# A change to a kernel

A Trainium2 kernel in Tile. Each change is traced through the code before it is run; then its result is given, and at the end why.

## The inputs

From the reference program:

~~~python
D_MODEL = 2048
BATCH = 1
SEQ = 256
DEPTH = 1
D_CONV = D_MODEL // 2
CONV_GROUPS = 8
CONV_WIDTH = 3
GLA_HEADS = 4
D_GLA_V = D_MODEL // 2
D_GLA_K = D_GLA_V // 2
HEAD_K = D_GLA_K // GLA_HEADS
HEAD_V = D_GLA_V // GLA_HEADS
GATE_RANK = 16
GATE_TAU = 16.0
CHUNK = 64
D_FF = 4 * D_MODEL
LN_EPS = 1e-5
RMS_EPS = 1e-6
DN_ALPHA = (2.0 * DEPTH) ** 0.25
DN_BETA = (8.0 * DEPTH) ** -0.25
PROJ_SIZES = (D_CONV, D_CONV, D_CONV, D_GLA_K, D_GLA_K, D_GLA_V, D_GLA_V, GATE_RANK)
D_IN_PROJ = sum(PROJ_SIZES)
PROJ_SPLITS = tuple(int(s) for s in np.cumsum(PROJ_SIZES)[:-1])
kernel_name = "hymba_conv_gla_deepnorm_block"
_first_inputs = setup_inputs
_narrow_inputs = setup_inputs
~~~

The reference program's inputs, by name, type and shape:

~~~text
x: float32 [1, 256, 2048]
w_in: float32 [1, 2048, 6160]
conv_w: float32 [1, 3, 1024]
conv_norm_g: float32 [1, 1024]
w_gate_up: float32 [1, 16, 512]
gate_bias: float32 [1, 512]
gla_norm_g: float32 [1, 1024]
w_out: float32 [1, 2048, 2048]
ln1_g: float32 [1, 2048]
ln1_b: float32 [1, 2048]
w_ff_up: float32 [1, 2048, 8192]
w_ff_down: float32 [1, 8192, 2048]
ln2_g: float32 [1, 2048]
ln2_b: float32 [1, 2048]
~~~

## The kernel

This version passes the check below.

~~~python
import math
from contextlib import ExitStack
import concourse.bass as bass
import concourse.tile as tile
from concourse import mybir
from concourse.masks import make_identity
from concourse._compat import with_exitstack
F32 = mybir.dt.float32
F32R = mybir.dt.float32r
U32 = mybir.dt.uint32
AF = mybir.ActivationFunctionType
ALU = mybir.AluOpType
AX = mybir.AxisListType
PSUM = bass.MemoryType.PSUM
DRAM = bass.MemoryType.DRAM
P = 128
D = 2048
SEQ = 256
NT = SEQ // P
DFF = 8192
NB = 512
KT = D // P
HEADS = 4
HK = 128
HV = 256
CHUNK = 64
RANK = 16
TAU = 16.0
LN_EPS = 1e-5
RMS_EPS = 1e-6
ALPHA = 2.0 ** 0.25
KC = 2
RAWK = 4
GROUP = 1024
LAG = 5
HL = 8
WARM = 10
C_B, C_C, C_U, C_Q, C_K, C_V, C_R, C_Z = 0, 1024, 2048, 3072, 3584, 4096, 5120, 6144
C_END = C_Z + RANK
@with_exitstack
def hymba_block(ctx, tc, x, w_in, conv_w, conv_g, w_gate, gate_b, gla_g, w_out,
                ln1_g, ln1_b, w_up, w_down, ln2_g, ln2_b, out):
    nc = tc.nc
    const = ctx.enter_context(tc.tile_pool(name="const", bufs=1))
    rawp = ctx.enter_context(tc.tile_pool(name="rawp", bufs=3))
    hlp = ctx.enter_context(tc.tile_pool(name="hlp", bufs=HL))
    tp8 = ctx.enter_context(tc.tile_pool(name="tp8", bufs=8))
    accp = ctx.enter_context(tc.tile_pool(name="accp", bufs=5, space=PSUM))
    miscp = ctx.enter_context(tc.tile_pool(name="miscp", bufs=3, space=PSUM))
    dramp = ctx.enter_context(tc.tile_pool(name="dramp", bufs=1, space=DRAM))
    ident = const.tile([P, P], F32, name="ident")
    make_identity(nc, ident)
    eps_ln = const.tile([P, 1], F32, name="eps_ln")
    nc.vector.memset(eps_ln, LN_EPS)
    eps_rms = const.tile([P, 1], F32, name="eps_rms")
    nc.vector.memset(eps_rms, RMS_EPS)
    one_b = const.tile([P, 1], F32, name="one_b")
    nc.vector.memset(one_b, 1.0)
    def acc_tile(name):
        return accp.tile([P, NB], F32, tag="acc", name=name)
    def misc_tile(name):
        return miscp.tile([P, NB], F32, tag="misc", name=name)
    warm_in = const.tile([P, P], F32, name="warm_in")
    nc.vector.memset(warm_in, 0.0)
    warm = misc_tile("warm")
    for i in range(WARM):
        nc.tensor.matmul(warm[:, :P], warm_in, warm_in, start=True, stop=True)
    def split(hi, lo, src):
        nc.scalar.copy(hi, src)
        nc.vector.tensor_sub(lo, src, hi.bitcast(F32))
    def weight_chunks(w, kts, segs, name, piece=RAWK):
        wv = w.rearrange("(kt p) n -> p kt n", p=P)
        raw = None
        ncol = sum(n for _, n in segs)
        for i in range(0, len(kts), KC):
            if i % RAWK == 0:
                raw = rawp.tile([P, RAWK, NB], F32, tag="raw", name=f"raw_{name}_{i}")
            j = i % RAWK
            if j % piece == 0:
                at = 0
                for c0, n in segs:
                    nc.sync.dma_start(raw[:, j:j + piece, at:at + n], wv[:, kts[i]:kts[i] + piece, c0:c0 + n])
                    at += n
            hi = hlp.tile([P, KC, NB], F32R, tag="hi", name=f"hi_{name}_{i}")
            lo = hlp.tile([P, KC, NB], F32R, tag="lo", name=f"lo_{name}_{i}")
            split(hi[:, :, :ncol], lo[:, :, :ncol], raw[:, j:j + KC, :ncol])
            yield kts[i:i + KC], hi, lo
    def products(ps, c0, ncol, chunk, lhs, first, last):
        cols = slice(c0, c0 + ncol)
        kts, whi, wlo = chunk
        for j, kt in enumerate(kts):
            ah, al = lhs(kt)
            f = first and j == 0
            e = last and j == len(kts) - 1
            nc.tensor.matmul(ps[:, :ncol], ah, whi[:, j, cols], start=f, stop=False)
            nc.tensor.matmul(ps[:, :ncol], ah, wlo[:, j, cols], start=False, stop=False)
            nc.tensor.matmul(ps[:, :ncol], al, whi[:, j, cols], start=False, stop=e)
    class Lagged:
        def __init__(self, lag):
            self.lag, self.late = lag, []
        def add(self, fn):
            fn(0)
            self.late.append(fn)
            if len(self.late) > self.lag:
                self.late.pop(0)(1)
        def flush(self):
            while self.late:
                self.late.pop(0)(1)
    def project(lagged, w, kts, segs, lhs, done, name, ps=None, first=True, last=True,
                piece=RAWK, before=None):
        ps = {} if ps is None else ps
        n = len(kts) // KC
        ncol = sum(c for _, c in segs)
        for i, chunk in enumerate(weight_chunks(w, kts, segs, name, piece)):
            if before is not None:
                before(i)
            def work(t, i=i, chunk=chunk):
                if t not in ps:
                    ps[t] = acc_tile(f"ps_{name}_{t}")
                products(ps[t], 0, ncol, chunk, lambda kt: lhs(kt, t), first and i == 0, last and i == n - 1)
                if i == n - 1 and last:
                    done(t, ps[t])
            lagged.add(work)
        return ps
    def transposed(src, hi, lo, name):
        pt = misc_tile(f"pt_{name}")
        for j in range(4):
            nc.tensor.transpose(pt[:, j * P:(j + 1) * P], src[:, j * P:(j + 1) * P], ident)
        split(hi, lo, pt.rearrange("p (a b) -> p a b", a=4))
    def inv_sqrt(pool, ms, eps_t, eps, n, name):
        s = pool.tile([P, n], F32, tag=f"is_s{n}", name=f"s_{name}")
        nc.scalar.activation(s, ms, AF.Sqrt, bias=eps_t)
        r = pool.tile([P, n], F32, tag=f"is_r{n}", name=f"r_{name}")
        nc.vector.reciprocal(r, s)
        q = pool.tile([P, n], F32, tag=f"is_q{n}", name=f"q_{name}")
        nc.vector.tensor_mul(q, r, r)
        nc.vector.scalar_tensor_tensor(q, ms, eps, q, op0=ALU.add, op1=ALU.mult)
        nc.vector.tensor_scalar(q, q, -0.5, 1.5, op0=ALU.mult, op1=ALU.add)
        nc.vector.tensor_mul(r, r, q)
        return r
    def row(v, n0, n):
        return v[n0:n0 + n].rearrange("(o n) -> o n", o=1).broadcast_to([P, n])
    def t8_pair(name):
        return [tp8.tile([P, 8, SEQ], F32R, tag="t8", name=f"{name}_{s}") for s in ("hi", "lo")]
    def put(src, pair, j, t, name):
        transposed(src, pair[0][:, 4 * j:4 * j + 4, t * P:(t + 1) * P],
                   pair[1][:, 4 * j:4 * j + 4, t * P:(t + 1) * P], name)
    def part(pairs, kt, t):
        hi, lo = pairs[kt // 8]
        return hi[:, kt % 8, t * P:(t + 1) * P], lo[:, kt % 8, t * P:(t + 1) * P]
    mixT = {}
    with ExitStack() as p1:
        keep = p1.enter_context(tc.tile_pool(name="keep", bufs=1))
        tmp = p1.enter_context(tc.tile_pool(name="tmp", bufs=1))
        cv = p1.enter_context(tc.tile_pool(name="cv", bufs=2))
        sm = p1.enter_context(tc.tile_pool(name="sm", bufs=2))
        xT = [t8_pair(f"xT{i}") for i in range(2)]
        xr = [tp8.tile([P, D], F32, tag="t8", name=f"xr_{t}") for t in range(NT)]
        def load_x(t, half):
            cols = slice(half * D // 2, (half + 1) * D // 2)
            nc.sync.dma_start(xr[t][:, cols], x[t * P:(t + 1) * P, cols])
            for j in range(2):
                c = 2 * half + j
                put(xr[t][:, c * NB:(c + 1) * NB], xT[half], j, t, f"x{t}{c}")
        def x_ahead(i):
            if i == 0:
                load_x(0, 0)
                load_x(1, 0)
            elif i in (2, 3):
                load_x(i - 2, 1)
        def xlhs(kt, t):
            return part(xT, kt, t)
        ones = tmp.tile([P, P], F32, tag="msk", name="ones")
        nc.gpsimd.memset(ones, 1.0 / TAU)
        cum = keep.tile([P, P], F32, name="cum")
        nc.gpsimd.affine_select(cum, ones, pattern=[[1, P]], compare_op=ALU.is_ge, fill=0.0, base=0, channel_multiplier=-1)
        nc.vector.memset(cum[0:CHUNK, CHUNK:P], 0.0)
        rest = keep.tile([P, P], F32, name="rest")
        nc.gpsimd.affine_select(rest, ones, pattern=[[-1, P]], compare_op=ALU.is_gt, fill=0.0, base=0, channel_multiplier=1)
        nc.vector.memset(rest[CHUNK:P, 0:CHUNK], 0.0)
        halves = keep.tile([P, 2], F32, name="halves")
        nc.vector.memset(halves, 0.0)
        nc.vector.memset(halves[0:CHUNK, 0:1], 1.0 / TAU)
        nc.vector.memset(halves[CHUNK:P, 1:2], 1.0 / TAU)
        sT = keep.tile([P, HEADS, P], F32, name="sT")
        nc.vector.memset(sT, 0.0)
        wgu = keep.tile([RANK + 1, HEADS * HK], F32, name="wgu")
        nc.scalar.dma_start(wgu[0:RANK, :], w_gate)
        nc.scalar.dma_start(wgu[RANK:RANK + 1, :], gate_b.rearrange("(o n) -> o n", o=1))
        zlT = keep.tile([RANK + 1, SEQ], F32, name="zlT")
        nc.vector.memset(zlT, 1.0)
        qk = [keep.tile([P, 2, HEADS * HK], F32, name=f"qk_{t}") for t in range(NT)]
        vs = [keep.tile([P, HEADS, HV], F32, name=f"v_{t}") for t in range(NT)]
        las = [keep.tile([P, HEADS * HK], F32, name=f"la_{t}") for t in range(NT)]
        lag0 = Lagged(0)
        def block(segs, done, name, **kw):
            project(lag0, w_in, list(range(KT)), segs, xlhs, done, name, **kw)
        def flat(a):
            return a.rearrange("p a b -> p (a b)")
        def gates(t, zl_ps):
            zl = sm.tile([P, RANK], F32, tag="zl", name=f"zl_{t}")
            nc.vector.tensor_copy(zl, zl_ps)
            pz = misc_tile(f"pz_{t}")
            nc.tensor.transpose(pz[0:RANK, 0:P], zl, ident)
            nc.vector.tensor_copy(zlT[0:RANK, t * P:(t + 1) * P], pz[0:RANK, 0:P])
            z = misc_tile(f"z_{t}")
            nc.tensor.matmul(z, zlT[:, t * P:(t + 1) * P], wgu, start=True, stop=True)
            e = las[t]
            nc.scalar.activation(e, z, AF.Abs)
            nc.scalar.activation(e, e, AF.Exp, scale=-1.0)
            nc.scalar.activation(e, e, AF.Ln, bias=one_b)
            nc.vector.scalar_tensor_tensor(las[t], z, 0.0, e, op0=ALU.min, op1=ALU.subtract)
        sources = [(C_Q, NB), (C_K, NB), (C_Z, RANK), (C_V, 2 * NB)]
        total = sum(n for _, n in sources)
        widths = [412, 412, 412, 414, 414]
        assert sum(widths) == total
        at = 0
        for i, width in enumerate(widths):
            segs, pieces, pos = [], [], 0
            for what, (c0, n) in enumerate(sources):
                lo_c, hi_c = max(at, pos), min(at + width, pos + n)
                if lo_c < hi_c:
                    segs.append((c0 + lo_c - pos, hi_c - lo_c))
                    pieces.append((what, lo_c - pos, lo_c - at, hi_c - lo_c))
                pos += n
            def done(t, ps, pieces=pieces):
                for what, d0, p0, n in pieces:
                    src = ps[:, p0:p0 + n]
                    if what == 2:
                        gates(t, src)
                    elif what == 3:
                        nc.scalar.copy(flat(vs[t])[:, d0:d0 + n], src)
                    else:
                        nc.scalar.copy(qk[t][:, what, d0:d0 + n], src)
            if i == 0:
                block(segs, done, f"p{i}", piece=KC, before=x_ahead)
            else:
                block(segs, done, f"p{i}")
            at += width
        states = tp8.tile([P, 2, HEADS, HV], F32, tag="t8", name="states")
        state, n_states = [None], [0]
        def gla_scores(t):
            ex = tp8.tile([P, 4, NB], F32, tag="t8", name=f"ex_{t}")
            bc = misc_tile(f"bc_{t}")
            nc.tensor.matmul(bc, cum, las[t], start=True, stop=True)
            e1, e2, e3, sq = (ex[:, i, :] for i in range(4))
            nc.scalar.activation(e1, bc, AF.Exp)
            nc.scalar.activation(e2, bc, AF.Exp, scale=-1.0)
            be = misc_tile(f"be_{t}")
            nc.tensor.matmul(be, rest, las[t], start=True, stop=True)
            nc.scalar.activation(e3, be, AF.Exp)
            pd = misc_tile(f"pd_{t}")
            for h in range(HEADS):
                nc.tensor.matmul(pd[:, 2 * h:2 * h + 2], las[t][:, h * HK:(h + 1) * HK], halves, start=True, stop=True)
            dec = sm.tile([P, HEADS, 2], F32, tag="dec", name=f"dec_{t}")
            nc.scalar.activation(flat(dec), pd[:, 0:2 * HEADS], AF.Exp)
            nc.vector.scalar_tensor_tensor(e1, qk[t][:, 0, :], HK ** -0.5, e1, op0=ALU.mult, op1=ALU.mult)
            nc.vector.tensor_mul(e2, qk[t][:, 1, :], e2)
            nc.vector.tensor_mul(e3, qk[t][:, 1, :], e3)
            qT = tmp.tile([P, HEADS, P], F32, tag="qT", name=f"qT_{t}")
            kT = tmp.tile([P, HEADS, P], F32, tag="kT", name=f"kT_{t}")
            for s, dst in ((e1, qT), (e2, kT)):
                pt = misc_tile(f"pqk_{t}")
                for h in range(HEADS):
                    nc.tensor.transpose(pt[:, h * P:(h + 1) * P], s[:, h * HK:(h + 1) * HK], ident)
                nc.scalar.copy(flat(dst), pt)
            pss = misc_tile(f"pss_{t}")
            for h in range(HEADS):
                nc.tensor.matmul(pss[:, h * P:(h + 1) * P], kT[:, h, :], qT[:, h, :], start=True, stop=True)
            for h in range(HEADS):
                nc.vector.copy_predicated(sT[:, h, :], cum.bitcast(U32), pss[:, h * P:(h + 1) * P])
            return qT, e3, dec, sq
        def gla_out(t, qT, ke, dec, sq):
            before = []
            for c in range(2):
                before.append(state[0])
                if t == NT - 1 and c == 1:
                    continue
                new = states[:, n_states[0] % 2]
                n_states[0] += 1
                rows = slice(c * CHUNK, (c + 1) * CHUNK)
                for hp in range(HEADS // 2):
                    pdl = misc_tile(f"pdl_{t}_{c}_{hp}")
                    for j in range(2):
                        h = 2 * hp + j
                        nc.tensor.matmul(pdl[:, j * HV:(j + 1) * HV], ke[rows, h * HK:(h + 1) * HK],
                                         vs[t][rows, h, :], start=True, stop=True)
                        if state[0] is None:
                            nc.vector.tensor_copy(new[:, h, :], pdl[:, j * HV:(j + 1) * HV])
                        else:
                            nc.vector.scalar_tensor_tensor(new[:, h, :], state[0][:, h, :], dec[:, h, c:c + 1],
                                                           pdl[:, j * HV:(j + 1) * HV], op0=ALU.mult, op1=ALU.add)
                state[0] = new
            o = flat(qk[t])
            ss = sm.tile([P, HEADS], F32, tag="ss", name=f"ss_{t}")
            for hp in range(HEADS // 2):
                po = misc_tile(f"po_{t}_{hp}")
                for j in range(2):
                    h = 2 * hp + j
                    cols = slice(j * HV, (j + 1) * HV)
                    nc.tensor.matmul(po[:, cols], sT[:, h, :], vs[t][:, h, :], start=True, stop=False,
                                     skip_group_check=True)
                    for c in range(2):
                        if before[c] is not None:
                            rows = slice(c * CHUNK, (c + 1) * CHUNK)
                            nc.tensor.matmul(po[rows, cols], qT[:, h, rows], before[c][:, h, :],
                                             start=False, stop=True, skip_group_check=True)
                nc.vector.tensor_copy(o[:, hp * NB:(hp + 1) * NB], po)
            for h in range(HEADS):
                nc.scalar.activation(sq[:, 0:HV], o[:, h * HV:(h + 1) * HV], AF.Square, accum_out=ss[:, h:h + 1])
            nc.vector.tensor_scalar(ss, ss, 1.0 / HV, None, op0=ALU.mult)
            rstd = inv_sqrt(sm, ss, eps_rms, RMS_EPS, HEADS, f"gla_{t}")
            for h in range(HEADS):
                cols = slice(h * HV, (h + 1) * HV)
                nc.vector.tensor_scalar(o[:, cols], o[:, cols], rstd[:, h:h + 1], None, op0=ALU.mult)
        for t in range(NT):
            gla_out(t, *gla_scores(t))
        pad = dramp.tile([2, SEQ + 2, NB], F32, name="pad")
        zrow = sm.tile([2, NB], F32, tag="zrow", name="zrow", bufs=1)
        nc.vector.memset(zrow, 0.0)
        for j in range(2):
            nc.scalar.dma_start(pad[j, 0:2, :], zrow)
        def conv_block(j):
            c_sb, h_sb = {}, {}
            cw = [cv.tile([P, NB], F32, tag=f"cw{i}", name=f"cw_{j}_{i}", bufs=1) for i in range(3)]
            for i in range(3):
                nc.sync.dma_start(cw[i], row(conv_w[i], j * NB, NB))
            cg = cv.tile([P, NB], F32, tag="cg", name=f"cg_{j}", bufs=1)
            nc.sync.dma_start(cg, row(conv_g, j * NB, NB))
            def done_c(t, ps):
                c_sb[t] = cv.tile([P, NB], F32, tag="c", name=f"c_{j}_{t}")
                nc.scalar.copy(c_sb[t], ps)
            def done_u(t, ps):
                y = c_sb[t]
                h0 = cv.tile([P, NB], F32, tag="h0", name=f"h0_{j}_{t}", bufs=1)
                h1 = cv.tile([P, NB], F32, tag="h1", name=f"h1_{j}_{t}", bufs=1)
                h2 = cv.tile([P, NB], F32, tag="h2", name=f"h2_{j}_{t}", bufs=1)
                nc.vector.tensor_mul(h0, ps, y)
                nc.scalar.dma_start(pad[j, 2 + t * P:2 + (t + 1) * P, :], h0)
                nc.scalar.dma_start(h1, pad[j, 1 + t * P:1 + (t + 1) * P, :])
                nc.scalar.dma_start(h2, pad[j, t * P:(t + 1) * P, :])
                nc.vector.tensor_mul(y, h0, cw[2])
                nc.vector.tensor_mul(h1, h1, cw[1])
                nc.vector.tensor_add(y, y, h1)
                nc.vector.tensor_mul(h2, h2, cw[0])
                nc.vector.tensor_add(y, y, h2)
            def done_b(t, ps):
                y = c_sb[t]
                nc.vector.tensor_mul(y, ps, y)
                sq = cv.tile([P, NB], F32, tag="h0", name=f"csq_{j}_{t}", bufs=1)
                nc.scalar.activation(sq, y, AF.Square)
                ss = sm.tile([P, 4], F32, tag="css", name=f"css_{j}_{t}")
                nc.vector.tensor_reduce(ss, sq.rearrange("p (g c) -> p g c", g=4), axis=AX.X, op=ALU.add)
                nc.vector.tensor_scalar(ss, ss, 1.0 / P, None, op0=ALU.mult)
                rstd = inv_sqrt(sm, ss, eps_rms, RMS_EPS, 4, f"cv_{j}_{t}")
                for g in range(4):
                    cols = slice(g * P, (g + 1) * P)
                    nc.vector.scalar_tensor_tensor(y[:, cols], y[:, cols], rstd[:, g:g + 1], cg[:, cols],
                                                   op0=ALU.mult, op1=ALU.mult)
                put(y, mixT["conv"], j, t, f"c{j}{t}")
            return done_c, done_u, done_b
        for j in range(2):
            dc, du, db = conv_block(j)
            block([(C_C + j * NB, NB)], dc, f"c{j}")
            block([(C_U + j * NB, NB)], du, f"u{j}")
            if j == 0:
                mixT["conv"] = t8_pair("mixT_conv")
            block([(C_B + j * NB, NB)], db, f"b{j}")
        mixT["gla"] = t8_pair("mixT_gla")
        for j in range(2):
            gg = cv.tile([P, NB], F32, tag="cg", name=f"gg_{j}", bufs=1)
            nc.sync.dma_start(gg, row(gla_g, j * NB, NB))
            def done_r(t, ps, j=j, gg=gg):
                r = cv.tile([P, NB], F32, tag=f"cw{t}", name=f"r_{j}_{t}", bufs=1)
                nc.scalar.activation(r, ps, AF.Silu)
                nc.vector.tensor_mul(r, r, gg)
                y = flat(qk[t])[:, j * NB:(j + 1) * NB]
                nc.vector.tensor_mul(r, r, y)
                put(r, mixT["gla"], j, t, f"g{j}{t}")
            block([(C_R + j * NB, NB)], done_r, f"r{j}")
    with ExitStack() as p2:
        yp = p2.enter_context(tc.tile_pool(name="yp", bufs=1))
        gbp = p2.enter_context(tc.tile_pool(name="gbp", bufs=1))
        ht = p2.enter_context(tc.tile_pool(name="ht", bufs=2))
        sm2 = p2.enter_context(tc.tile_pool(name="sm2", bufs=2))
        ys = []
        for t in range(NT):
            y = yp.tile([P, D], F32, name=f"y_{t}")
            nc.scalar.dma_start(y, x[t * P:(t + 1) * P, :])
            ys.append(y)
        x1T = []
        def gains(g, b, name):
            gt = gbp.tile([P, D], F32, tag="g", name=f"g_{name}")
            bt = gbp.tile([P, D], F32, tag="b", name=f"b_{name}")
            nc.scalar.dma_start(gt, row(g, 0, D))
            nc.scalar.dma_start(bt, row(b, 0, D))
            return gt, bt
        def layer_norm(t, stats, gt, bt, name, done, shared=False):
            y = ys[t]
            mv = sm2.tile([P, 2], F32, tag="mv", name=f"mv_{name}_{t}")
            nc.vector.bn_aggr(mv, stats)
            rstd = inv_sqrt(sm2, mv[:, 1:2], eps_ln, LN_EPS, 1, f"{name}_{t}")
            for b in range(D // NB):
                cols = slice(b * NB, (b + 1) * NB)
                if shared and b == 0:
                    shift = sm2.tile([P, 1], F32, tag="shift", name=f"shift_{name}_{t}")
                    nc.scalar.mul(shift, mv[:, 0:1], -1.0)
                    nc.scalar.activation(y[:, cols], y[:, cols], AF.Identity, bias=shift)
                    nc.gpsimd.tensor_mul(y[:, cols], y[:, cols], gt[:, cols])
                    nc.scalar.activation(y[:, cols], y[:, cols], AF.Copy, scale=rstd)
                    nc.gpsimd.tensor_add(y[:, cols], y[:, cols], bt[:, cols])
                    nc.scalar.dma_start(out[t * P:(t + 1) * P, cols], y[:, cols])
                    continue
                nc.vector.scalar_tensor_tensor(y[:, cols], y[:, cols], mv[:, 0:1], gt[:, cols],
                                               op0=ALU.subtract, op1=ALU.mult)
                nc.vector.scalar_tensor_tensor(y[:, cols], y[:, cols], rstd, bt[:, cols],
                                               op0=ALU.mult, op1=ALU.add)
                done(b, cols)
        table = sm2.tile([P, 1], F32, tag="table", name="table", bufs=1)
        nc.scalar.activation(table, eps_ln, AF.Sqrt)
        lag = Lagged(LAG)
        g1, b1 = gains(ln1_g, ln1_b, "ln1")
        stats1 = [sm2.tile([P, 4, 6], F32, tag=f"st{t}", name=f"st1_{t}") for t in range(NT)]
        def mlhs(kt, t):
            return part([mixT["conv"], mixT["gla"]], kt, t)
        left = {0: 4, 1: 4}
        def done_mix(t, ps, nb):
            cols = slice(nb * NB, (nb + 1) * NB)
            y = ys[t]
            nc.vector.scalar_tensor_tensor(y[:, cols], y[:, cols], ALPHA, ps, op0=ALU.mult, op1=ALU.add)
            nc.vector.bn_stats(stats1[t][:, nb, :], y[:, cols])
            left[t] -= 1
            if left[t] == 0:
                def done(b, cols):
                    if b % 2 == 0 and t == 0:
                        x1T.append(t8_pair(f"x1T{b // 2}"))
                    put(y[:, cols], x1T[b // 2], b % 2, t, f"x1_{t}{b}")
                layer_norm(t, stats1[t], g1, b1, "ln1", done)
        def mix(nb, kts, ps, first, last):
            return project(lag, w_out, kts, [(nb * NB, NB)], mlhs, lambda t, p: done_mix(t, p, nb),
                           f"o{nb}_{kts[0]}", ps=ps, first=first, last=last)
        gk, ck = list(range(8, 16)), list(range(8))
        pss = [mix(nb, ck, {}, True, False) for nb in range(2)]
        for nb in range(2):
            mix(nb, gk, pss[nb], False, True)
        for nb in range(2, 4):
            mix(nb, ck + gk, {}, True, True)
        NG = DFF // GROUP
        GK = GROUP // P
        HB = NB // 2
        stats2 = [sm2.tile([P, D // HB, 6], F32, tag=f"st2{t}", name=f"st2_{t}") for t in range(NT)]
        left2 = {0: D, 1: D}
        gb2 = []
        def x1lhs(kt, t):
            return part(x1T, kt, t)
        def up(g):
            hT = t8_pair(f"hT_{g}")
            for i in range(GROUP // NB):
                def done(t, ps, i=i):
                    r = ht.tile([P, NB], F32, tag="relu", name=f"relu_{g}_{i}_{t}")
                    nc.scalar.activation(r, ps, AF.Relu)
                    nc.vector.tensor_mul(r, r, r)
                    put(r, hT, i, t, f"h{g}_{i}_{t}")
                project(lag, w_up, list(range(KT)), [(g * GROUP + i * NB, NB)], x1lhs, done, f"up{g}_{i}")
            return hT
        def down(g, hT):
            def hlhs(kt, t):
                return part([hT], kt - g * GK, t)
            def add(t, ps, c0, n):
                cols = slice(c0, c0 + n)
                y = ys[t]
                nc.vector.scalar_tensor_tensor(y[:, cols], y[:, cols], ALPHA if g == 0 else 1.0, ps,
                                               op0=ALU.mult, op1=ALU.add)
                if g < NG - 1:
                    return
                for c in range(c0, c0 + n, HB):
                    nc.vector.bn_stats(stats2[t][:, c // HB, :], y[:, c:c + HB])
                left2[t] -= n
                if left2[t] == 0:
                    def store(b, cols):
                        nc.sync.dma_start(out[t * P:(t + 1) * P, cols], y[:, cols])
                    layer_norm(t, stats2[t], *gb2, "ln2", store, shared=t == NT - 1)
            kts = list(range(g * GK, (g + 1) * GK))
            for c0 in range(0, D, NB):
                if g == NG - 1 and c0 == D - NB:
                    chunks = list(weight_chunks(w_down, kts, [(c0, NB)], f"dn{g}_{c0}"))
                    n = len(chunks)
                    while len(lag.late) + n > HL:
                        lag.late.pop(0)(1)
                    ps0 = acc_tile("ps_last_0")
                    for i, chunk in enumerate(chunks):
                        products(ps0, 0, NB, chunk, lambda kt: hlhs(kt, 0), i == 0, i == n - 1)
                    add(0, ps0, c0, NB)
                    lag.flush()
                    for h0 in range(0, NB, HB):
                        ps1 = acc_tile(f"ps_last_{h0}")
                        for i, chunk in enumerate(chunks):
                            products(ps1[:, :HB], h0, HB, chunk, lambda kt: hlhs(kt, 1), i == 0, i == n - 1)
                        add(1, ps1[:, :HB], c0 + h0, HB)
                else:
                    project(lag, w_down, kts, [(c0, NB)], hlhs, lambda t, ps, c0=c0: add(t, ps, c0, NB),
                            f"dn{g}_{c0}")
        prev = up(0)
        for g in range(1, NG):
            cur = up(g)
            down(g - 1, prev)
            prev = cur
        gb2.extend(gains(ln2_g, ln2_b, "ln2"))
        down(NG - 1, prev)
        lag.flush()
_INS = ["x", "w_in", "conv_w", "conv_norm_g", "w_gate_up", "gate_bias", "gla_norm_g", "w_out",
        "ln1_g", "ln1_b", "w_ff_up", "w_ff_down", "ln2_g", "ln2_b"]
def kernel(**inputs):
    import numpy as _np
    import concourse.bacc as _bacc
    import concourse.tile as _tile
    from concourse import mybir as _mybir
    from concourse.bass_utils import run_bass_kernel_spmd as _run
    nc = _bacc.Bacc("TRN2", target_bir_lowering=False, num_devices=1)
    arrays, args = {}, []
    for name in _INS:
        a = _np.ascontiguousarray(inputs[name])[0]
        a = _np.ascontiguousarray(a)
        arrays[f"in_{name}_dram"] = a
        args.append(nc.dram_tensor(f"in_{name}_dram", a.shape, _mybir.dt.from_np(a.dtype), kind="ExternalInput").ap())
    o = nc.dram_tensor("out_0_dram", (SEQ, D), F32, kind="ExternalOutput").ap()
    with _tile.TileContext(nc) as tc:
        hymba_block(tc, *args, o)
    r = _run(nc, [arrays], core_ids=[0])
    return _np.asarray(r.results[0]["out_0_dram"]).reshape(1, SEQ, D)
~~~

## The check

Each version is built for the chip and then run in the instruction-level simulator with its race detector on. The run must end, and the outputs must be finite and agree with the reference within bounds. A version can fail by a data race, a semaphore race, a deadlock, NaN or inf, wrong values, a read of memory that it has not written, or a refusal by the build. The simulator fills memory that was never written with NaN and refuses most reads of bytes that still belong to an earlier tile. Tile gives a tile its slot at its first write; tiles of one tag take their slots in the order in which the code first writes them, while other ready work may be reordered; a deadlock over slots is found when the kernel is built.

## Change 1, to the kernel above

~~~diff
--- before.py
+++ after.py
@@ -60,11 +60,11 @@
         return accp.tile([P, NB], F32, tag="acc", name=name)
     def misc_tile(name):
         return miscp.tile([P, NB], F32, tag="misc", name=name)
-    warm_in = const.tile([P, P], F32, name="warm_in")
-    nc.vector.memset(warm_in, 0.0)
+    zeros = const.tile([P, P], F32, name="zeros")
+    nc.vector.memset(zeros, 0.0)
     warm = misc_tile("warm")
     for i in range(WARM):
-        nc.tensor.matmul(warm[:, :P], warm_in, warm_in, start=True, stop=True)
+        nc.tensor.matmul(warm[:, :P], zeros, zeros, start=True, stop=True)
     def split(hi, lo, src):
         nc.scalar.copy(hi, src)
         nc.vector.tensor_sub(lo, src, hi.bitcast(F32))
@@ -184,11 +184,23 @@
         nc.vector.memset(halves[CHUNK:P, 1:2], 1.0 / TAU)
         sT = keep.tile([P, HEADS, P], F32, name="sT")
         nc.vector.memset(sT, 0.0)
-        wgu = keep.tile([RANK + 1, HEADS * HK], F32, name="wgu")
-        nc.scalar.dma_start(wgu[0:RANK, :], w_gate)
-        nc.scalar.dma_start(wgu[RANK:RANK + 1, :], gate_b.rearrange("(o n) -> o n", o=1))
-        zlT = keep.tile([RANK + 1, SEQ], F32, name="zlT")
-        nc.vector.memset(zlT, 1.0)
+        ZP = 32
+        wraw = tp8.tile([3 * ZP, HEADS * HK], F32, tag="t8", name="wraw")
+        nc.vector.memset(wraw, 0.0)
+        for i in range(3):
+            nc.scalar.dma_start(wraw[i * ZP:i * ZP + RANK, :], w_gate)
+            nc.scalar.dma_start(wraw[i * ZP + RANK:i * ZP + RANK + 1, :], gate_b.rearrange("(o n) -> o n", o=1))
+        wgu = keep.tile([3 * ZP, HEADS * HK], F32R, name="wgu")
+        nc.scalar.copy(wgu, wraw)
+        nc.vector.tensor_sub(wgu[ZP:2 * ZP, :], wraw[ZP:2 * ZP, :], wgu[ZP:2 * ZP, :].bitcast(F32))
+        zparts = keep.tile([P, 3, ZP], F32R, name="zparts")
+        nc.vector.memset(zparts.bitcast(F32), 0.0)
+        nc.vector.memset(zparts[:, 0:2, RANK:RANK + 1].bitcast(F32), 1.0)
+        zlT = keep.tile([3 * ZP, P], F32R, name="zlT")
+        cumr = keep.tile([P, P], F32R, name="cumr")
+        nc.scalar.copy(cumr, cum)
+        restr = keep.tile([P, P], F32R, name="restr")
+        nc.scalar.copy(restr, rest)
         qk = [keep.tile([P, 2, HEADS * HK], F32, name=f"qk_{t}") for t in range(NT)]
         vs = [keep.tile([P, HEADS, HV], F32, name=f"v_{t}") for t in range(NT)]
         las = [keep.tile([P, HEADS * HK], F32, name=f"la_{t}") for t in range(NT)]
@@ -198,13 +210,14 @@
         def flat(a):
             return a.rearrange("p a b -> p (a b)")
         def gates(t, zl_ps):
-            zl = sm.tile([P, RANK], F32, tag="zl", name=f"zl_{t}")
-            nc.vector.tensor_copy(zl, zl_ps)
+            nc.scalar.copy(zparts[:, 0, :RANK], zl_ps)
+            nc.scalar.copy(zparts[:, 1, :RANK], zl_ps)
+            nc.vector.tensor_sub(zparts[:, 2, :RANK], zl_ps, zparts[:, 0, :RANK].bitcast(F32))
             pz = misc_tile(f"pz_{t}")
-            nc.tensor.transpose(pz[0:RANK, 0:P], zl, ident)
-            nc.vector.tensor_copy(zlT[0:RANK, t * P:(t + 1) * P], pz[0:RANK, 0:P])
+            nc.tensor.transpose(pz[:3 * ZP, :P], flat(zparts.bitcast(F32)), ident)
+            nc.scalar.copy(zlT, pz[:3 * ZP, :P])
             z = misc_tile(f"z_{t}")
-            nc.tensor.matmul(z, zlT[:, t * P:(t + 1) * P], wgu, start=True, stop=True)
+            nc.tensor.matmul(z, zlT, wgu, start=True, stop=True)
             e = las[t]
             nc.scalar.activation(e, z, AF.Abs)
             nc.scalar.activation(e, e, AF.Exp, scale=-1.0)
@@ -241,13 +254,17 @@
         state, n_states = [None], [0]
         def gla_scores(t):
             ex = tp8.tile([P, 4, NB], F32, tag="t8", name=f"ex_{t}")
+            parts = [tmp.tile([P, HEADS * HK], F32R, tag=f"la{j}", name=f"la{j}_{t}") for j in range(2)]
+            split(*parts, las[t])
             bc = misc_tile(f"bc_{t}")
-            nc.tensor.matmul(bc, cum, las[t], start=True, stop=True)
+            for j, la in enumerate(parts):
+                nc.tensor.matmul(bc, cumr, la, start=j == 0, stop=j == 1)
             e1, e2, e3, sq = (ex[:, i, :] for i in range(4))
             nc.scalar.activation(e1, bc, AF.Exp)
             nc.scalar.activation(e2, bc, AF.Exp, scale=-1.0)
             be = misc_tile(f"be_{t}")
-            nc.tensor.matmul(be, rest, las[t], start=True, stop=True)
+            for j, la in enumerate(parts):
+                nc.tensor.matmul(be, restr, la, start=j == 0, stop=j == 1)
             nc.scalar.activation(e3, be, AF.Exp)
             pd = misc_tile(f"pd_{t}")
             for h in range(HEADS):
@@ -316,10 +333,8 @@
         for t in range(NT):
             gla_out(t, *gla_scores(t))
         pad = dramp.tile([2, SEQ + 2, NB], F32, name="pad")
-        zrow = sm.tile([2, NB], F32, tag="zrow", name="zrow", bufs=1)
-        nc.vector.memset(zrow, 0.0)
         for j in range(2):
-            nc.scalar.dma_start(pad[j, 0:2, :], zrow)
+            nc.scalar.dma_start(pad[j, 0:2, :].rearrange("r (b c) -> (r b) c", c=P), zeros[0:2 * NB // P, :])
         def conv_block(j):
             c_sb, h_sb = {}, {}
             cw = [cv.tile([P, NB], F32, tag=f"cw{i}", name=f"cw_{j}_{i}", bufs=1) for i in range(3)]
~~~

### Trace

1. Hunks in order.
- Hunk 1: renames `warm_in` to `zeros`. It is the same `const` tile [128,128] with the same memset and feeds the same ten matmuls.
- Hunk 2: `wraw` (tag `t8`, [96,512]) with six DMAs; `wgu` becomes F32R [96,512]; new `zparts` [128,3,32], `cumr` and `restr`; `zlT` shrinks to [96,128] F32R.
- Hunk 3: `gates` writes three parts, makes one transpose to `pz[:96,:128]`, one copy and one F32R matmul.
- Hunk 4: `gla_scores` splits `las[t]` into tags `la0`/`la1` in `tmp`; `bc` and `be` become two-matmul groups.
- Hunk 5: `zrow` goes; the pad rows are filled from `zeros[0:8,:]`.

2. Hunk 1. The name `warm_in` has no remaining use. `zeros` lives in `const`, which spans the whole kernel, so a read in the convolution phase meets its own tile, written only by `nc.vector.memset(zeros, 0.0)`.

3. `wraw` contents. The memset covers all 96 partitions. Trip i=0 writes rows 0..15 and row 16; i=1 rows 32..47 and 48; i=2 rows 64..79 and 80. Rows 17..31, 49..63 and 81..95 stay zero. Could a DMA land before the memset? The bytes overlap in one tile, so Tile orders the pair, and it orders `nc.scalar.copy(wgu, wraw)` after all seven writers.

4. `wgu` contents. The copy writes three rounded replicas. Then `nc.vector.tensor_sub(wgu[ZP:2 * ZP, :], wraw[ZP:2 * ZP, :], wgu[ZP:2 * ZP, :].bitcast(F32))` replaces rows 32..63 by raw minus rounded. Does the in-place output spoil its input? Input 1 and the output are the same addresses element for element, so each is read before it is replaced. Both SBUF inputs start at partition 32, so the Trainium skill's warning on VectorE inputs in different quadrants is not met. The rows are hi, lo, hi.

5. `zparts` contents. The first memset zeroes [128,96]; the second sets column 16 of parts 0 and 1 to one. `gates` writes columns 0..15: part 0 hi, part 1 hi, part 2 `zl_ps` minus hi. The subtraction has one PSUM input and one SBUF input, within the one-PSUM-tensor limit. Columns 17..31 remain zero, so the transpose reads no unwritten byte.

6. Pairing. After the transpose, zlT row 32p+c holds part p, column c. The matmul sums hi·Whi + hi·Wlo + lo·Whi, with bias 1·bhi + 1·blo + 0·bhi. That matches the three terms in `products`, and the bias is added once. The pad rows give 0·0.

7. Shapes. `flat(zparts.bitcast(F32))` is [128,96]; the output `pz[:96,:128]` is 512 bytes of one bank. `flat` is defined above `gates`. The matmul has K=96, M=128, N=512: one 2 KiB bank. Both operands are F32R and were written as F32R by the copy or the subtraction. `zparts` has F32-typed memsets, but its only TensorE reader takes F32.

8. Reuse between t=0 and t=1. `zparts` and `zlT` are now single. For t=1 the copies into `zparts` overwrite what the t=0 transpose reads, and the copy into `zlT` overwrites what the t=0 matmul reads. Both pairs are ordinary WAR within tracked tiles, and the t=0 matmul needs nothing from t=1. No cycle forms. The Z columns 1024..1039 fall wholly in the third width (824..1235), so `gates` runs once per t with 16 columns.

9. `t8` slots, eight in all. First writes: `wraw`, then xr_0, xr_1 and the four xT tiles interleaved: seven. `ex_0` is eighth; `states` is ninth and `ex_1` tenth. Can the ninth wait for ever? `wraw` is released after the copy and the subtraction, which depend only on the memset and DMAs; xr_0 and xr_1 are released after their transposes. With three freed, `states` and `ex_1` fit. Later, xT 4 + conv 2 + gla 2 = 8, with `states` and both `ex` finished. `wraw` takes 2048 bytes of an 8192-byte slot.

10. Phase-1 SBUF per partition, small tiles padded to 32 bytes.
- `const`: 512 + 3·32 + 512 = 1120. `rawp`: 3·8192 = 24576. `hlp`: 2·8·4096 = 65536. `tp8`: 65536. Subtotal 156768.
- `keep`: cum 512, rest 512, halves 32, sT 2048, wgu 2048, zparts 384, zlT 512, cumr 512, restr 512, qk 8192, vs 8192, las 4096 = 27552.
- `tmp`: 512 + 2048 + 2048 + 2·2048 = 8704.
- `cv`: cw 6144, cg 2048, c 4096, h0/h1/h2 6144 = 18432.
- `sm`: dec 64, ss 64, three is_ tags 192, css 64 = 384.
Total 211840. The Trainium skill puts usable SBUF at about 208 KiB, or 212992 bytes; 1152 remain. Keeping the 2048-byte `zrow` would have overrun, so its removal is what makes the additions fit. A further fixed reservation above 1152 bytes would break this; nothing printed shows one.

11. `cumr` and `restr`. The copies follow the selects and the corner memsets, so they read final values, 0 or 1/16. A power of two survives rounding. `cum` itself remains for `copy_predicated`.

12. `split(*parts, las[t])`. Tile `la0` gets the rounded value and `la1` the remainder. For t=1 each waits for the t=0 `bc` and `be` matmuls, the tile's last readers; those wait only on the split of `las[0]`, on `cumr` and `restr`, and on misc banks. Misc rotation is still three tiles, evacuated in turn, with no extra misc tile in this function.

13. Accumulation. `bc` runs with `start` true then false in its own bank, nothing between on the same bank; `be` likewise. The PSUM rule (first matmul clears the bits, the rest add) is met. `pd` still reads F32 `las[t]` against F32 `halves`, unmixed.

14. Pad fill. `pad[j, 0:2, :]` is [2,512], steps 512 and 1. Splitting gives b=4 with step 128, and (r b) merges because 4·128 = 512, giving [8,128]. `zeros[0:2 * NB // P, :]` is 2·512//128 = 8 rows by 128. Shapes agree and all 1024 elements are written. Does the later read of row 1 in `done_u` at t=0 still see them? `pad[j, 1:129, :]` overlaps the fill in the same DRAM tile, so the dependency stands. No read of `zrow` remains.

15. Weighing. No order, slot or value fault was found. The riskiest new access is the 96-row gate matmul, closed by the full memsets of `wraw` and `zparts` and by the hi/hi/lo against hi/lo/hi pairing. The remaining exposure is SBUF room, about 1.1 KiB to spare, and after that an unprinted builder rule on F32R. The forecast is that the version passes.

Verdict before the run: it passes the check (chance of passing: 85 in 100).

### Result

The version passed the check.

## Why change 1 passed

A near version was refused by the build:

~~~text
ValueError: Not enough space for pool "sm" with 2.375 kb per partition, max_allocated=0 in MemoryType.SB. There was 1.34375 kb per partition left
  Pool allocated at kernel.py:156
  line 545, in kernel: hymba_block(tc, *args, o)
~~~

From that version to this one:

~~~diff
--- before.py
+++ after.py
@@ -61,9 +61,9 @@
     def misc_tile(name):
         return miscp.tile([P, NB], F32, tag="misc", name=name)
-    warm_in = const.tile([P, P], F32, name="warm_in")
-    nc.vector.memset(warm_in, 0.0)
+    zeros = const.tile([P, P], F32, name="zeros")
+    nc.vector.memset(zeros, 0.0)
     warm = misc_tile("warm")
     for i in range(WARM):
-        nc.tensor.matmul(warm[:, :P], warm_in, warm_in, start=True, stop=True)
+        nc.tensor.matmul(warm[:, :P], zeros, zeros, start=True, stop=True)
     def split(hi, lo, src):
         nc.scalar.copy(hi, src)
@@ -334,8 +334,6 @@
             gla_out(t, *gla_scores(t))
         pad = dramp.tile([2, SEQ + 2, NB], F32, name="pad")
-        zrow = sm.tile([2, NB], F32, tag="zrow", name="zrow", bufs=1)
-        nc.vector.memset(zrow, 0.0)
         for j in range(2):
-            nc.scalar.dma_start(pad[j, 0:2, :], zrow)
+            nc.scalar.dma_start(pad[j, 0:2, :].rearrange("r (b c) -> (r b) c", c=P), zeros[0:2 * NB // P, :])
         def conv_block(j):
             c_sb, h_sb = {}, {}
~~~

The version holds where SBUF space was tightest. The change adds 4992 bytes per partition net to `keep` and `tmp`: `la0` and `la1` 4096, `cumr` and `restr` 1024, `zparts` 384, less 512 from the narrower `zlT`. With the base kernel's `zrow` kept, the last pool does not fit.

The near version shows this. Its `sm` is 384 bytes of small tags plus 2048 for `zrow`, 2432 bytes, the message's 2.375 kb. The message leaves 1.34375 kb, 1376 bytes: short by 1056. Dropping `zrow = sm.tile([2, NB], F32, tag="zrow", name="zrow", bufs=1)` and sourcing the pad rows from `zeros[0:2 * NB // P, :]`, already held in `const`, brings `sm` to 384 and leaves 992.

The base kernel kept `zrow` safely because it lacked the 4992 bytes: by the same count, with two 64-byte `zl` buffers in `sm`, it needed 209024 of 212832.

The replacement source is sound: `zeros` is memset once and never rewritten, and [8,128] matches the rearranged pad rows.

The deciding rule, that all open pools must fit together, comes from the message; the skill's "≈208 KiB usable" is 160 bytes above the limit this count implies.

On a chip. No chip run of this version is shown, and a pass in the simulator leaves that open.

The trace in hindsight. The forecast was right. Step 10 decided it: its `sm` sum of 384 bytes and its claim that keeping `zrow` would overrun are both confirmed, since 384 + 2048 = 2432 is the message's pool size.

False in step 10: "1152 remain". The other pools sum to 211456 and the message left 1376 before `sm`, so 992 remain; 160 bytes of the 212992 assumed were not available, for a cause the printed code does not show. Step 15's "about 1.1 KiB to spare" repeats it.

The result settles step 15's doubt about room and about an unprinted F32R rule, for the build and the simulator. No step rested on left-out lines.

To carry over. When a change adds resident tiles to a nearly full SBUF, sum every pool open at once in bytes and check whether a small constant tile, such as a zero source, can be served by one already held.
